# A change to a kernel

A Trainium2 kernel in raw Bass. Each change is traced through the code before it is run; then its result is given, and at the end why.

## The inputs

From the reference program:

~~~python
D_MODEL = 1024
BATCH = 1
SEQ = 512
DEPTH = 1
DEC_BATCH = 1
DEC_SEQ = 64
PAST_LEN = 256
CHUNK = 64
QBLOCK = 128
HEAD_DIM = 64
A_HEADS = 8
A_KV_HEADS = 2
IDX_HEADS = 8
IDX_DIM = 64
B_HEADS = 4
TOPK_MAX = 256
D_FF = -(-8 * D_MODEL // (3 * 256)) * 256
ROPE_THETA = 10000.0
EPS = 1e-6
A_WIDTH = A_HEADS * HEAD_DIM
A_KV_WIDTH = A_KV_HEADS * HEAD_DIM
IDX_Q_WIDTH = IDX_HEADS * IDX_DIM
B_QK_WIDTH = B_HEADS * 2 * HEAD_DIM
B_V_WIDTH = B_HEADS * 2 * HEAD_DIM
IN_SPLITS = (A_WIDTH, A_KV_WIDTH, A_KV_WIDTH, IDX_Q_WIDTH, IDX_DIM, IDX_HEADS,
             B_QK_WIDTH, B_QK_WIDTH, B_V_WIDTH, D_MODEL, D_MODEL)
IN_COLS = sum(IN_SPLITS)
SPLIT_POINTS = tuple(sum(IN_SPLITS[:i + 1]) for i in range(len(IN_SPLITS) - 1))
IDX_SCALE = (IDX_HEADS * IDX_DIM) ** -0.5
ATTN_SCALE = HEAD_DIM ** -0.5
kernel_name = 'hybrid_dsa_diff_stream_encoder_step'
_drawn_inputs = setup_inputs
def setup_inputs(seed: int = 0) -> dict:
    key = jax.random.key(seed)
    ks = jax.random.split(key, 32)
    D = D_MODEL
    def nrm(k, shape, scale):
        return jax.random.normal(k, shape, jnp.float32) * scale
    return {
        'x_prompt': nrm(ks[0], (BATCH, SEQ, D), 1.0),
        'x_sample': nrm(ks[1], (DEC_BATCH, DEC_SEQ, D), 1.0),
        'cache_a_k': nrm(ks[2], (DEPTH, DEC_BATCH, PAST_LEN, A_KV_HEADS, HEAD_DIM), 1.0),
        'cache_a_v': nrm(ks[3], (DEPTH, DEC_BATCH, PAST_LEN, A_KV_HEADS, HEAD_DIM), 1.0),
        'cache_idx_k': nrm(ks[4], (DEPTH, DEC_BATCH, PAST_LEN, IDX_DIM), 1.0),
        'cache_b_k': nrm(ks[5], (DEPTH, DEC_BATCH, PAST_LEN, B_HEADS, 2, HEAD_DIM), 1.0),
        'cache_b_v': nrm(ks[6], (DEPTH, DEC_BATCH, PAST_LEN, B_HEADS, 2 * HEAD_DIM), 1.0),
        'c_prompt': nrm(ks[7], (BATCH, D), 1.0),
        'c_sample': nrm(ks[8], (DEC_BATCH, D), 1.0),
        'w_ada': nrm(ks[9], (DEPTH, D, 6 * D), 0.5 * D ** -0.5),
        'b_ada': nrm(ks[10], (DEPTH, 6 * D), 0.02),
        'g_pre_mix': 1.0 + nrm(ks[11], (DEPTH, D), 0.05),
        'g_post_mix': 1.0 + nrm(ks[12], (DEPTH, D), 0.05),
        'g_pre_ffn': 1.0 + nrm(ks[13], (DEPTH, D), 0.05),
        'g_post_ffn': 1.0 + nrm(ks[14], (DEPTH, D), 0.05),
        'w_in': nrm(ks[15], (DEPTH, D, IN_COLS), D ** -0.5),
        'lam_q1': nrm(ks[16], (DEPTH, HEAD_DIM), 0.1),
        'lam_k1': nrm(ks[17], (DEPTH, HEAD_DIM), 0.1),
        'lam_q2': nrm(ks[18], (DEPTH, HEAD_DIM), 0.1),
        'lam_k2': nrm(ks[19], (DEPTH, HEAD_DIM), 0.1),
        'w_o_a': nrm(ks[20], (DEPTH, A_WIDTH, D), A_WIDTH ** -0.5),
        'w_o_b': nrm(ks[21], (DEPTH, B_V_WIDTH, D), B_V_WIDTH ** -0.5),
        'w_out': nrm(ks[22], (DEPTH, D, D), D ** -0.5),
        'w_gate': nrm(ks[23], (DEPTH, D, D_FF), D ** -0.5),
        'w_up': nrm(ks[24], (DEPTH, D, D_FF), D ** -0.5),
        'w_down': nrm(ks[25], (DEPTH, D_FF, D), D_FF ** -0.5),
    }
def setup_inputs(seed=0):
    import zlib
    import numpy as np
    out = dict(_drawn_inputs(seed))
    spreads = {}
    factors = {'g_post_mix': 3.707, 'g_pre_ffn': 2.902, 'g_post_ffn': 3.882}
    for name, (base, spread) in spreads.items():
        noise = np.random.default_rng([zlib.crc32(name.encode()), seed]).standard_normal(out[name].shape)
        drawn = base * np.exp(spread * noise) if base else spread * noise
        out[name] = __import__('jax').numpy.asarray(drawn.astype(out[name].dtype))
    for name, factor in factors.items():
        out[name] = (out[name] * factor).astype(out[name].dtype)
    return out
~~~

## The kernel

This version passes the check below. Parts that the changes do not touch are left out, as marked.

~~~python
import math
from contextlib import ExitStack
import numpy as np
import concourse.bass as bass
from concourse import mybir
F32 = mybir.dt.float32
F32R = mybir.dt.float32r
ALU = mybir.AluOpType
ACT = mybir.ActivationFunctionType
AX = mybir.AxisListType
P = 128
D = 1024
KC = D // P
NS, NP_ = 64, 512
T = NS + NP_
HALF = T // 2
# ... lines 17 to 19 left out
FF = 2816
FC = FF // P
AW, AKV, IQ, IH = 512, 128, 512, 8
BW = 512
TOPK_P, TOPK_S = min(256, NP_ // 4), min(256, (PAST + NS) // 4)
VW = AKV + BW
VWI = VW + IH
# ... lines 27 to 33 left out
FAR = 1e30
BLK_DOWN = FC // 2
KH = KC // 2
# ... lines 37 to 42 stand in the diff
NMOV = [max(n, 256) for n in NKEY]
NBLK = [-(-n // P) for n in NKEY]
VBLK = [0, 3, 3, 3, 3]
QUSE = [NS, P, P, P, P]
# ... lines 47 to 50 left out
RING, RAW, RAW0 = 3, 3, 7
RAW_A = 6
RAW_V = 7
N_ADA0, N_ADA, QW = 16, 32, 256
# ... lines 55 to 65 left out
    ch += FILL_B + FILL_A
    ch += [("wo", d) for d in range(KC)]
    return ch
# ... lines 69 to 74 stand in the diff
T_MADE = ("T1", "T3", "T2", "T4")
CH = plan()
C_OUT = len(CH)
# ... lines 78 to 80 left out
ROPES = [c for c in CH if c[0] in ("ki", "qi", "kb", "qb", "ka", "qa")]
ROPE_AT = {c: i for i, c in enumerate(ROPES)}
KTILES = [c for c in ROPES if c[0][0] == "k"]
# ... lines 84 to 134 left out
    for _ in rounds:
# ... lines 136 to 186 left out
def build(nc, a, o):
    with ExitStack() as ctx:
        base = -(-nc.sbuf_base // 64) * 64
        at = {"x": base}
        def own_hi_at(a0):
            return -(-(a0 + 2 * KC * T * 4) // 64) * 64
        def sb(name, shape, dt=F32, where=None):
            n = int(np.prod(shape[1:])) * 4
            off = where
            if where is None:
                off = at["x"]
                at["x"] += -(-n // 32) * 32
            assert off + n <= nc.sbuf_usable_end, name
            return nc.alloc_sbuf_tensor_at(name, shape, dt, offset=off), off + n
        cos, _ = sb("cos", [P, T])
        sin, _ = sb("sin", [P, T])
        off_cos, off_sin = base, base + T * 4
        off_cs = at["x"]
        cf, _ = sb("cf", [P, KC, 32])
        row, _ = sb("row", [P, QW])
        ident, _ = sb("ident", [P, P])
        ones, _ = sb("ones", [P, P])
        ada, _ = sb("ada", [P, 48, 2])
        bada, _ = sb("bada", [P, 48, 2])
        gains, _ = sb("gains", [P, 4, KC])
        gs, _ = sb("gs", [P, 2, KC, 2])
        gg, _ = sb("gg", [P, 2, KC, 2])
        ct, _ = sb("ct", [P, KC, 2])
        hmask, _ = sb("hmask", [P, 2])
        wis, _ = sb("wis", [P, 5, IH])
        lam, _ = sb("lam", [P, 3])
        eps, _ = sb("eps", [P, 1])
        nmx, _ = sb("nmx", [P, NU, 2])
        esum, _ = sb("esum", [P, NU, 2])
        rsum, _ = sb("rsum", [P, NU, 2])
        nlr, _ = sb("nlr", [P, 20])
        osq, _ = sb("osq", [P, 20])
        orms, _ = sb("orms", [P, 20])
        top8, _ = sb("top8", [P, 8])
        scratch, _ = sb("scratch", [P, 1])
        shift_g, _ = sb("shift_g", [P, 2])
        shift_u, _ = sb("shift_u", [P, 2])
        raw_off = at["x"]
        raw, _ = sb("raw", [P, RAW, 1024])
        off_whi = at["x"]
        whi, _ = sb("whi", [P, RING, 1024], F32R)
        off_wlo = at["x"]
        wlo, _ = sb("wlo", [P, RING, 1024], F32R)
        h_off = at["x"]
        hh, e1 = sb("hh", [P, KC, T], F32R)
        hl, _ = sb("hl", [P, KC, T], F32R)
# ... lines 238 to 240 left out
        A0 = at["x"]
# ... lines 242 to 245 left out
        oT, _ = sb("oT", [P, KC, T], F32, A0)
# ... lines 247 to 303 left out
        x1, _ = sb("x1", [P, KC, T], F32, A0)
        off_sq1 = -(-(off_oth + 96) // 64) * 64
        sq1, off_ymo = sb("sq1", [P, KC, T], F32, off_sq1)
        ymo, off_hf1 = sb("ymo", [P, KC, T], F32, off_ymo)
# ... lines 308 to 312 left out
        off_r1 = n
        rstd1, n = sb("rstd1", [P, T], F32, n)
        rms1, n = sb("rms1", [P, T], F32, n)
        assert n <= A1
        rstd2, _ = sb("rstd2", [P, T], F32, A1)
        own_hi, off_p1 = sb("own_hi", [P, 1024], F32R, own_hi_at(A0))
        off_own_lo = A1 + 3072
# ... lines 320 to 330 stand in the diff
        assert off_b[3] + KC * HX * 4 <= A0
        SLOT, TB, FT = 512 * 4, KH * HX * 4, T * 4
        off_sraw = A0 + KC * T * 4
        sraw, n = sb("sraw", [P, 4, 1024], F32, off_sraw)
        off_k0 = n
        assert off_k0 + SLOT <= own_hi_at(A0)
        off_k0_lo = off_p1
# ... lines 338 to 340 left out
        off_s = -(-n // 64) * 64
        ssum, off_t2 = sb("ssum", [P, 4, 512], F32, off_s)
        off_t3 = off_sq1
        assert off_t2 + TB <= off_sq1
        off_kk1 = off_t3 + 2 * TB
        assert off_kk1 + 4 * SLOT <= off_ymo
        off_k3 = off_ymo + 3 * TB
# ... lines 348 to 357 left out
        gt, _ = sb("gt", [P, T], F32, off_cos)
# ... lines 359 to 366 left out
        fl = [sb(f"fl{t}", [P, T], F32R, off_f[t])[0] for t in range(FC)]
# ... lines 368 to 370 left out
        fh = [sb(f"fh{t}", [P, T], F32R, places[t // 2][0] + t % 2 * FT)[0] for t in range(FC)]
        FH_AFTER = [places[t // 2][1] for t in range(FC)]
        BD = BLK_DOWN * P * 4
        rawd, n = sb("rawd", [P, 2, BLK_DOWN * P], F32, off_sraw)
        dhi0, n = sb("dhi0", [P, BLK_DOWN * P], F32R, n)
        assert n <= off_k0 + SLOT
        dlo0, n = sb("dlo0", [P, BLK_DOWN * P], F32R, off_kk1)
        assert n <= off_kk1 + 4 * SLOT
        dhi1, n = sb("dhi1", [P, BLK_DOWN * P], F32R, off_s)
# ... lines 380 to 389 stand in the diff
        pj = [pj4[:, 0:2, :], pj4[:, 2:4, :]]
        lg = pb("lg", [P, 2, 512])
        tb = pb("tb", [P, 512])
        pvb = pb("pvb", [P, 512])
        def sem(name):
            return ctx.enter_context(nc.semaphore(name))
        c_in, misc_in, trig_in, vcache_in = sem("c_in"), sem("misc_in"), sem("trig_in"), sem("vcache_in")
        xres_in = sem("xres_in")
        raw0_in = [sem(f"raw0_in{i}") for i in range(RAW0)]
        raw_in = [sem(f"raw_in{i}") for i in range(RAW)]
        rawa_in = [sem(f"rawa_in{i}") for i in range(RAW_A)]
        x_in = [sem(f"x_in{i}") for i in range(2)]
        down_in = [sem(f"down_in{i}") for i in range(2)]
        cache_in = [sem(f"cache_in{i}") for i in range(len(KTILES))]
# ... lines 404 to 410 stand in the diff
        w_hi = sem("w_hi")
        w_lo = sem("w_lo")
        gs_ready, xn_ready, hf_act = sem("gs_ready"), sem("xn_ready"), sem("hf_act")
# ... lines 414 to 416 left out
        down_used = sem("down_used")
        pj_full = sem("pj_full")
        pj_act = sem("pj_act")
# ... lines 420 to 423 left out
        sq_ready, rstd_ready, x1_ready = sem("sq_ready"), sem("rstd_ready"), sem("x1_ready")
# ... lines 425 to 433 left out
                                                sem("o_ready"))
        on_rms, on_ready, osq_ready = sem("on_rms"), sem("on_ready"), sem("osq_ready")
        ot_hi, ot_lo = sem("ot_hi"), sem("ot_lo")
# ... lines 437 to 444 stand in the diff
        sraw_in = [sem(f"sraw_in{i}") for i in range(4)]
        s_ready, st_hi, st_lo, st_full = sem("s_ready"), sem("st_hi"), sem("st_lo"), sem("st_full")
        t_ready, t_hi, t_lo, pads = sem("t_ready"), sem("t_hi"), sem("t_lo"), sem("pads")
# ... lines 448 to 451 left out
        d_hi, d_lo = sem("d_hi"), sem("d_lo")
        first_full, first_out, sg_ready = sem("first_full"), sem("first_out"), sem("sg_ready")
        SCHED = schedule()
        takers = []
        tile_of = {}
# ... lines 457 to 460 left out
        tile("A", "stat0")
        for s in SCHED:
            if s[0] == "end":
                tile("A", s[1])
            elif s[0] == "v":
                tile("A", ("v", s[1]))
            elif s[0] == "otr":
                tile("A" if s[2] in OT_ACT else "D", ("otr", s[2]))
        for d in range(KC):
            tile("D", ("ob", d))
            tile("D", ("oa", d))
        T_OUT = len(takers)
        takers += ["A"] * KC
        T_GU = len(takers)
# ... lines 475 to 481 stand in the diff
        def taken(n, who):
            return takers[:n + 1].count(who)
        def pj_free(pe, n):
            if n >= 2:
                who = takers[n - 2]
                pe.wait_ge(pj_act if who == "A" else pj_dve, taken(n - 2, who))
        SPANS = ((1, 0, NS), (0, NS, T))
        HALF_SPANS = (((1, 0, NS), (0, NS, HALF)), ((0, HALF, T),))
        COLS = (slice(0, HALF), slice(HALF, T))
        S_BANK = (pvb[:, 0:HALF], lg[:, 0, 0:HALF])
        def two(ap):
            return ap.rearrange("p (a b) -> p a b", a=2)
        def pj_view(n):
            return pj[n % 2][:, :, 0:HALF]
# ... lines 496 to 505 left out
        def wait_down(eng, d, k):
            if d >= 0:
                if k == 0:
                    eng.wait_ge(down_used, d + 1)
                else:
                    eng.wait_ge(pj_full, full(T_DN + d))
# ... lines 512 to 516 left out
        def wait_pair_lo(eng, i):
            wait_operand_lo(eng, i, POOL_LO[-1])
            wait_operand_lo(eng, i, N_PROD - 1)
        def wait_down_lo(eng, d, k):
            if d:
# ... lines 522 to 527 stand in the diff
            return N_PROD * i + k + 1
        def operand_free(eng, i, k):
            if i:
                eng.wait_ge(st_full, made(i - 1, k))
            elif k == 0:
                eng.wait_ge(pj_full, full(T_OUT + KC - 1))
# ... lines 534 to 564 left out
            eng.wait_ge(pj_act, taken(tile_of[c], "A"))
# ... lines 566 to 611 left out
        def _(sp):
# ... lines 613 to 688 left out
            for h in range(2):
                sp.dma_start(xres[h][:, :, :], a["xT"][:, :, COLS[h]]).then_inc(xres_in, 16)
            for c in range(C_OUT + 10, C_GU + N_STD):
                load(c)
            for i in range(N_PAIR):
                for m in range(2):
                    if i < 2:
                        sp.wait_ge(pj_full, full(T_OUT + KC - 1))
                    else:
# ... lines 698 to 703 stand in the diff
                        wait_pair_lo(sp, N_PAIR - 2 + k)
                    elif d == 1:
                        sp.wait_ge(d_lo_vec, k + 1)
# ... lines 707 to 716 stand in the diff
                sp.wait_ge(s, 16)
        @block.scalar
        def _(act):
            def hi(c):
# ... lines 721 to 723 left out
                act.activation(parts_of(c)[0], raw_of(c), ACT.Copy).then_inc(w_hi, 1)
            def hi_v(k):
                act.wait_ge(rawv_in[k % RAW_V], 16 * (k // RAW_V + 1))
                act.activation(wv_h[:, k, :], rawv[:, k % RAW_V, :], ACT.Copy).then_inc(wv_hi, 1)
            act.dma_start(ct[:, :, :], a["cT"]).then_inc(c_in, 16)
            for dst, src in ((ident, "ident"), (bada, "bada"), (gains, "gains"), (lamv, "lamv"), (hmask, "hmask")):
                act.dma_start(dst[...], a[src]).then_inc(misc_in, 16)
# ... lines 731 to 733 left out
            def rows(n):
# ... lines 735 to 737 left out
                act.activation(row[:, :], lg[:, n % 2, 0:QW], ACT.Copy).then_inc(ada_sb, 1)
            def rms(tile, dst, n):
                act.wait_ge(pj_full, full(tile))
# ... lines 741 to 743 left out
            def modulate0(kc):
# ... lines 745 to 748 left out
                for w, c0, c1 in SPANS:
                    ins = act.activation(hf0[:, kc % 3, c0:c1], xt[:, kc, c0:c1], ACT.Identity,
                                         bias=ada[:, kc, w:w + 1], scale=gs[:, 0, kc, w:w + 1])
# ... lines 752 to 793 left out
            def rope_split(c):
# ... lines 795 to 798 left out
                if name in KT_AT:
# ... lines 800 to 802 left out
                    dst = kz_of(name)
# ... lines 804 to 835 left out
            for s in SCHED:
# ... lines 837 to 872 left out
                elif s[0] == "exp":
# ... lines 874 to 880 left out
                    for m in range(2):
                        src = lg[:, m, 0:NKEY[t]] if diff else ee[:, u % 3, m, 0:NKEY[t]]
                        ins = act.activation(ee[:, u % 3, m, 0:NKEY[t]], src, ACT.Exp, bias=nmx[:, u, m:m + 1],
                                             scale=-1.0, accum_out=esum[:, u, m:m + 1])
# ... lines 885 to 906 left out
            for d in range(KC):
# ... lines 908 to 911 left out
                act.activation(mh[:, d, :], mt[:, :], ACT.Copy).then_inc(m_hi, 1)
                hi(AT[("wo", d)] + RING)
            def y_tile(n, d, sq):
                act.wait_ge(pj_full, full(n))
                act.activation(two(sq[:, d, :]), pj_view(n), ACT.Square).then_inc(ysq_ready, 1)
                gained(ymo[:, d, :], 0, n, d, 0)
                gained(ymo[:, d, :], 0, n, d, 1).then_inc(pj_act, 1)
            def gained(dst, norm, n, d, h):
                for w, c0, c1 in HALF_SPANS[h]:
                    ins = act.activation(dst[:, c0:c1], pj[n % 2][:, h, c0 - h * HALF:c1 - h * HALF], ACT.Copy,
                                         scale=gg[:, norm, d, w:w + 1])
                return ins
            def rms_half(h):
                act.activation(rms1[:, COLS[h]], S_BANK[h], ACT.Sqrt, bias=eps[:, 0:1], scale=1.0 / D).then_inc(rms_ready, 1)
            def square_free(d):
                if d >= 3:
                    act.wait_ge(acc_ready, N_SUM0 + d - 2)
# ... lines 929 to 947 stand in the diff
                ada_period(KC + d)
                y_tile(T_OUT + d, d, sq1)
                hi(C_OUT + d + RING)
            hi(C_GU + 1)
            ada_period(2 * KC - 1)
            for h in range(2):
                for d in (KC - 2, KC - 1):
                    n = T_OUT + d
                    if h:
                        act.wait_ge(pj_full, full(n))
                    else:
                        act.wait_ge(y7_full, d - KC + 3)
                    act.activation(sq1[:, d, COLS[h]], pj[n % 2][:, h, 0:HALF], ACT.Square).then_inc(ysq_ready, 1)
                    ins = gained(ymo[:, d, :], 0, n, d, h)
                    if h:
                        ins.then_inc(pj_act, 1)
# ... lines 964 to 966 left out
            act.activation(hf1[1][:, :, HALF:HALF + 2], ada[:, 3 * KC:4 * KC, :], ACT.Copy).then_inc(shift_ready, 1)
            act.wait_ge(pads, 1)
            def scaled(h, kc):
                act.wait_ge(x1_ready, h * KC // 2 + kc // 2 + 1)
                for w, c0, c1 in HALF_SPANS[h]:
                    ins = act.activation(hf1[h][:, kc, c0 - h * HALF:c1 - h * HALF], x1[:, kc, c0:c1], ACT.Copy,
                                         scale=gs[:, 1, kc, w:w + 1])
# ... lines 974 to 1037 left out
            def hi_down(d, k):
                act.wait_ge(down_in[k], 16 * (d + 1))
                if d:
                    wait_down(act, d - 1, k)
                else:
                    wait_pair_lo(act, N_PAIR - 1)
                    act.wait_ge(st_full, made(N_PAIR - 1, k))
                act.activation(dhi[k][:, :], rawd[:, k, :], ACT.Copy).then_inc(d_hi, 1)
            def f_whole(t0, t1):
                for t in range(t0, t1):
                    act.wait_ge(f_ready, t + 1)
                    act.wait_ge(st_full, made(N_PAIR - 1, FH_AFTER[t]))
                    act.activation(fh[t][:, :], fx[t][:, :], ACT.Copy).then_inc(f_hi, 1)
# ... lines 1051 to 1064 left out
            hi_down(0, 1)
            f_whole(6, 10)
            silu(N_PAIR - 1)
            f_whole(10, FC)
# ... lines 1069 to 1079 stand in the diff
            pool.memset(ones[:, :], 1.0).then_inc(consts, 1)
            pool.memset(eps[:, :], EPS).then_inc(consts, 1)
            def lo(c):
# ... lines 1083 to 1089 left out
                pool.tensor_tensor(rest, raw_of(c), whole.bitcast(F32), ALU.subtract).then_inc(w_lo, 1)
# ... lines 1091 to 1130 left out
            for i in range(N_PAIR):
                if i:
                    pool.wait_ge(st_full, made(i - 1, 5))
                for k in POOL_LO:
# ... lines 1135 to 1137 left out
                    pool.tensor_tensor(op_lo[k][:, :], src, op_hi[k][:, :].bitcast(F32), ALU.subtract).then_inc(st_lo, 1)
                if i == 0:
                    pool.memset(acc2[:, :], 0.0).then_inc(acc_zero, 1)
                    pool.wait_ge(acc_zero, 2)
            def lo_down(d, k):
# ... lines 1143 to 1145 left out
                pool.tensor_tensor(dlo[k][:, :], rawd[:, k, :], dhi[k][:, :].bitcast(F32), ALU.subtract)\
                    .then_inc(d_lo, 1)
            for d in range(KC - 1):
# ... lines 1149 to 1160 stand in the diff
            def link(ins):
                chain[0] += 1
                ins.then_inc(dve, 1)
# ... lines 1164 to 1174 left out
            def scale0(half):
                v.wait_ge(ada_done, half + 1)
                k0, k1 = 4 * half, 4 * half + 4
                for w in range(2):
                    v.scalar_tensor_tensor(out=gs[:, 0, k0:k1, w], in0=ada[:, KC + k0:KC + k1, w], scalar=1.0,
                                           in1=gains[:, 0, k0:k1], op0=ALU.add, op1=ALU.mult).then_inc(gs_ready, 1)
            def normalise(kc):
                v.tensor_tensor(xt[:, kc, :], xt[:, kc, :], rstd0[:, :], ALU.mult).then_inc(xn_ready, 1)
# ... lines 1183 to 1246 left out
            def rope_lo_part(c):
# ... lines 1248 to 1250 left out
                if name in KT_AT:
                    dst = kz_of(name)
# ... lines 1253 to 1266 left out
            for s in SCHED:
# ... lines 1268 to 1315 left out
                elif s[0] == "qk":
# ... lines 1317 to 1324 left out
                    else:
                        v.wait_ge(tr_ready, sets_before(u - 2))
                        m_ = mb[:, MBOFF[t]:MBOFF[t] + n]
                        for m in range(2):
                            ins = v.tensor_tensor_reduce(out=ee[:, u % 3, m, 0:n], in0=lg[:, m, 0:n], in1=m_, scale=1.0,
                                                         scalar=FAR, op0=ALU.add, op1=ALU.min,
                                                         accum_out=nmx[:, u, m:m + 1])
# ... lines 1332 to 1405 left out
            def product(h, i):
                r2 = rstd1[:, COLS[h]].unsqueeze(1).to_broadcast([P, 2, HALF])
                y2 = ymo[:, 2 * i:2 * i + 2, COLS[h]]
                v.tensor_tensor(y2, y2, r2, ALU.mult).then_inc(yr_ready, 1)
            def residual(h, i):
                v.wait_ge(yr_ready, h * KC // 2 + i + 1)
                v.tensor_tensor(x1[:, 2 * i:2 * i + 2, COLS[h]], ymo[:, 2 * i:2 * i + 2, COLS[h]],
                                xres[h][:, 2 * i:2 * i + 2, :], ALU.add).then_inc(x1_ready, 1)
# ... lines 1414 to 1581 left out
            def down_rest(k):
                v.wait_ge(d_hi, k + 1)
                v.wait_ge(st_full, made(N_PAIR - 1, 2 if k == 0 else 1))
                v.tensor_tensor(dlo[k][:, :], rawd[:, k, :], dhi[k][:, :].bitcast(F32), ALU.subtract).then_inc(d_lo_vec, 1)
# ... lines 1586 to 1588 left out
            combine(N_PAIR - 1)
            rest_of_f(6, 8)
            down_rest(1)
            rest_of_f(8, 14)
# ... lines 1593 to 1609 stand in the diff
            def ada_chunk(k):
                n, kc = divmod(k, KC)
                if k < N_ADA0:
                    pe.wait_ge(raw0_in[k % RAW0], 16 * (k // RAW0 + 1))
# ... lines 1614 to 1700 left out
            for s in SCHED:
# ... lines 1702 to 1764 left out
                elif s[0] == "pv":
# ... lines 1766 to 1771 left out
                    for m in range(1 if diff else 2):
# ... lines 1773 to 1775 left out
                        at_ = m * P
# ... lines 1777 to 1853 left out
            for h in range(2):
                for q in range(2, 4):
# ... lines 1856 to 1862 left out
                    if h:
                        ins.then_inc(pj_full, 1)
# ... lines 1865 to 1867 left out
            def product(i, k):
                wait_operand_lo(pe, i, k)
                bank = (tb, lg[:, 0, :], lg[:, 1, :], pj4[:, 1, :], pj4[:, 2, :], pj4[:, 0, :], pvb)[k]
# ... lines 1871 to 1874 left out
                elif k == 3:
                    pe.wait_ge(pj_dve, taken(T_GU + N_STD - 1, "D"))
                name = PRODUCTS[k][1]
                if i == 0 and name in T_ORDER:
                    pe.wait_ge(t_lo, T_ORDER.index(name) + 1)
                for b in range(KH):
                    for j, (w, x) in enumerate(((op_hi, 0), (op_hi, 1), (op_lo, 0))):
                        ins = mm(bank[:, 0:HX], w[k][:, b * P:(b + 1) * P], moving[name][x][:, b, :],
                                 start=(b == 0 and j == 0), stop=(b == KH - 1 and j == 2))
                ins.then_inc(st_full, 1)
            for i in range(N_PAIR):
# ... lines 1886 to 1905 stand in the diff
                    wait_down_lo(pe, d, k)
                    for b in range(BLK_DOWN):
                        kc = BLK_DOWN * k + b
# ... lines 1909 to 1932 stand in the diff
    pe.matmul(dst, qh[:, q], kt[:, 0, m, k], start=True, stop=False)
    pe.matmul(dst, ql[:, q], kt[:, 0, m, k], start=False, stop=False)
    return pe.matmul(dst, qh[:, q], kt[:, 1, m, k], start=False, stop=True)
# ... lines 1936 to 1945 left out
IN_CHUNKS = ([(("ki", 0), pair(C_KI, C_KI))]
# ... lines 1947 to 1955 left out
def kernel(**inputs):
# ... lines 1957 to 1965 left out
    w_in = x["w_in"][0]
    ws = [chunk(w_in[:, cols]) for _, cols in IN_CHUNKS]
    rows_a = [r for j in range(4) for b in (j, j + 4) for r in range(b * HD, (b + 1) * HD)]
    w_o = _np.concatenate([x["w_o_a"][0][rows_a], x["w_o_b"][0]], axis=0)
    ws += [chunk(w_o[:, d * P:(d + 1) * P]) for d in range(KC)]
    ws += [chunk(x["w_out"][0][:, d * P:(d + 1) * P]) for d in range(KC)]
    for i in range(FC):
        ws += [chunk(x[n][0][:, i * P:(i + 1) * P]) for n in ("w_gate", "w_up")]
# ... lines 1974 to 1979 stand in the diff
    pos = _np.concatenate([PAST + _np.arange(NS), _np.arange(NP_)]).astype(_np.float32)
    half = HD // 2
    inv = (1.0 / (_np.float32(10000.0) ** (_np.arange(half, dtype=_np.float32) / _np.float32(half)))).astype(_np.float32)
    ang = (pos[None, :] * inv[:, None]).astype(_np.float32)
# ... lines 1984 to 1987 left out
    for name, j in KTILES:
        a_, b_ = ck[name] if name in ck else [x["cache_b_k"][0, 0, :, j, m] for m in range(2)]
        both = _np.concatenate([a_, b_], axis=1).T
# ... lines 1991 to 1997 stand in the diff
        "gains": _np.stack([columns(x[n][0]) for n in ("g_pre_mix", "g_post_mix", "g_pre_ffn", "g_post_ffn")], axis=1),
        "lamv": _np.broadcast_to(_np.stack([x[n][0] for n in ("lam_q1", "lam_q2", "lam_k1", "lam_k2")])[None], (P, 4, HD)),
        "hmask": _np.stack([own == 0, own == 1], axis=1).astype(_np.float32),
        "cos": _np.tile(cos, (4, 1)), "sin": _np.concatenate([-sin, -sin, sin, sin], axis=0),
        "ident": _np.eye(P, dtype=_np.float32),
        "cache_k": _np.stack(caches), "cache_v": cv.reshape(2, P, VW).transpose(1, 0, 2),
    }
    arrays = {k: _np.ascontiguousarray(v) for k, v in arrays.items()}
# ... lines 2006 to 2016 stand in the diff
    vs = r["out_v_s"]
    kb = _np.stack([k[KT_AT[("kb", h)]] for h in range(4)], axis=1)
    res = [y[NS:].reshape(1, NP_, D), y[:NS].reshape(1, NS, D)]
# ... lines 2020 to 2024 left out
    return tuple(_np.ascontiguousarray(t) for t in res)
~~~

## The check

Each version is built for the chip and then run in the instruction-level simulator with its race detector on. The run must end, and the outputs must be finite and agree with the reference within bounds. A version can fail by a data race, a semaphore race, a deadlock, NaN or inf, wrong values, a read of memory that it has not written, or a refusal by the build. The simulator fills memory that was never written with NaN and refuses most reads of bytes that still belong to an earlier tile.

## Change 1, to the kernel above

~~~diff
--- before.py
+++ after.py
@@ -37,6 +37,8 @@
 N_STD = 4
 N_PAIR = FC - N_STD // 2
 HX = HALF + 2
+NT = P
+NA = T - NT
 QCOL = [0] + [NS + P * i for i in range(4)]
 KCOL = [0] + [PAST + NS] * 4
 NKEY = [PAST + NS, P, 2 * P, 3 * P, 4 * P]
@@ -69,6 +71,10 @@
 PRODUCTS = (("A11", "B11"), ("S2", "T2"), ("A12", "B21"), ("S1", "T1"), ("S3", "T3"), ("A22", "T4"), ("S4", "B22"))
 POOL_LO = (3, 4, 5)
 HI_FIRST = (0, 3, 4, 5, 1, 2, 6)
+STEP_AFTER = (2, 3, 4, 5, 6, 8, 9, 10, 12, 13)
+N_EARLY = len(STEP_AFTER)
+STEP_SLOT = [j % 3 for j in range(N_EARLY)] + [1, 2, 0, 3, 4, 5, 1, 2, 0, 3, 4, 5]
+STEP_POOL = (15, 17, 19, 21)
 SUMS = ("S1", "S2", "S3", "S4")
 N_PROD = len(PRODUCTS)
 T_ORDER = ("T2", "T1", "T3", "T4")
@@ -320,11 +326,9 @@
         own_lo, n = sb("own_lo", [P, 1024], F32R, off_own_lo)
         assert n <= nc.sbuf_usable_end
         acc1, _ = sb("acc1", [P, T], F32, off_cos)
-        acc2, _ = sb("acc2", [P, T], F32, off_cs + 64)
+        acc2, _ = sb("acc2", [P, NA], F32, off_cs + 64)
         ft, _ = sb("ft", [P, T], F32, off_cos)
         sg, _ = sb("sg", [P, T], F32, off_sin)
-        rms3, _ = sb("rms3", [P, T], F32, off_cos)
-        rstd3, _ = sb("rstd3", [P, T], F32, off_sin)
         off_b = [h_off, h_off + KC * HX * 4, off_l2, off_l2 + KC * HX * 4]
         hh2 = [sb(f"hh2_{h}", [P, KC, HX], F32R, off_b[h])[0] for h in range(2)]
         hl2 = [sb(f"hl2_{h}", [P, KC, HX], F32R, off_b[2 + h])[0] for h in range(2)]
@@ -380,10 +384,27 @@
         dlo1, n = sb("dlo1", [P, BLK_DOWN * P], F32R, n)
         assert n <= off_t2 + TB
         dhi, dlo = [dhi0, dhi1], [dlo0, dlo1]
-        off_y = [raw_off, raw_off + 2 * FT, off_b[1] + TB, off_b[3] + TB]
-        ymix = [sb(f"ymix{i}", [P, 2, T], F32, off_y[i])[0] for i in range(KC // 2)]
-        sq2 = [sb(f"sq2_{i}", [P, T], F32, at_)[0] for i, at_ in enumerate((own_hi_at(A0), off_k0_lo + SLOT, off_k3))]
+        off_y = [raw_off, raw_off + 2 * NA * 4, off_b[1] + TB, off_b[3] + TB]
+        ymix = [sb(f"ymix{i}", [P, 2, NA], F32, off_y[i])[0] for i in range(KC // 2)]
+        ROW = D * 4
+        off_e = off_sraw + 3 * BD
+        off_sq = (off_e + 2 * ROW, off_s + 2 * BD, off_kk1 + BD)
+        assert off_sq[0] + NA * 4 <= off_s and off_sq[1] + NA * 4 <= off_t3 and off_sq[2] + NA * 4 <= off_ymo
+        sq2 = [sb(f"sq2_{i}", [P, NA], F32, off_sq[i])[0] for i in range(3)]
+        rms3, _ = sb("rms3", [P, NA], F32, off_sq[0])
+        off_step = [(raw_off + 4 * NA * 4, off_r1 + 2 * FT), (off_k3, off_cos), (off_e, off_e + ROW),
+                    (off_sraw, off_sraw + ROW), (off_sraw + 2 * ROW, off_sraw + 3 * ROW), (off_s, off_s + ROW)]
+        assert off_step[0][0] + ROW <= off_whi and off_step[0][1] + ROW <= off_own_lo and off_k3 + ROW <= off_hf1
+        assert off_cos + ROW <= off_cs + 64 and off_step[4][1] + ROW <= off_e and off_s + 2 * ROW <= off_s + 2 * BD
+        wt_raw = [sb(f"wt_raw{s}", [P, D], F32, at_[0])[0] for s, at_ in enumerate(off_step)]
+        wt_lo = [sb(f"wt_lo{s}", [P, D], F32R, at_[0])[0] for s, at_ in enumerate(off_step)]
+        wt_hi = [sb(f"wt_hi{s}", [P, D], F32R, at_[1])[0] for s, at_ in enumerate(off_step)]
+        gT, _ = sb("gT", [P, D], F32, off_kk1)
+        ytok, _ = sb("ytok", [P, D], F32, off_step[1][0])
+        junk, _ = sb("junk", [P, 512], F32, off_step[1][1])
+        tstat = top8
         g_raw = nc.dram_tensor("g_raw", (KC, P, 2, T), F32, kind="Internal").ap()
+        g_row = nc.dram_tensor("g_row", (1, P, KC), F32, kind="Internal").ap()
         def pb(name, shape):
             return ctx.enter_context(nc.psum_tensor(name, shape, F32))
         pj4 = pb("pj", [P, 4, 512])
@@ -404,7 +425,6 @@
         k_out = [sem(f"k_out{i}") for i in range(len(KTILES))]
         vp_out, vs_out = sem("vp_out"), sem("vs_out")
         y_out = sem("y_out")
-        y_base = sem("y_base")
         g_out = [sem(f"g_out{i}") for i in range(2)]
         g_in = [sem(f"g_in{i}") for i in range(2)]
         gate_ready = sem("gate_ready")
@@ -437,8 +457,12 @@
         m_ready, m_hi, m_lo = sem("m_ready"), sem("m_hi"), sem("m_lo")
         ysq_ready, acc_ready, acc_zero = sem("ysq_ready"), sem("acc_ready"), sem("acc_zero")
         yr_ready = sem("yr_ready")
-        last_full, last_out = sem("last_full"), sem("last_out")
-        stat3_full, rms3_ready, yr3_ready = sem("stat3_full"), sem("rms3_ready"), sem("yr3_ready")
+        step_hi, step_lo, step_used = sem("step_hi"), sem("step_lo"), sem("step_used")
+        g_row_in = sem("g_row_in")
+        xt_full, xt_out = sem("xt_full"), sem("xt_out")
+        tok_full, tok_sq, tok_y = sem("tok_full"), sem("tok_sq"), sem("tok_y")
+        stat3_full, rms3_ready, yr3_ready, x2_ready = (sem("stat3_full"), sem("rms3_ready"), sem("yr3_ready"),
+                                                       sem("x2_ready"))
         gg_ready = sem("gg_ready")
         f_ready, f_hi, f_lo = sem("f_ready"), sem("f_hi"), sem("f_lo")
         y7_full, stat_full, rms_ready, shift_ready = sem("y7_full"), sem("stat_full"), sem("rms_ready"), sem("shift_ready")
@@ -475,7 +499,6 @@
         takers += ["D"] * N_STD
         T_DN = len(takers)
         takers += ["A"] * KC
-        tile_of["stat3"] = len(takers); takers.append("A")
         N_SUM0 = (KC - 1) + (KC - 2)
         def full(n):
             return n + 1
@@ -522,6 +545,32 @@
                 eng.wait_ge(d_lo, 2 * (d - 1) + k + 1)
             else:
                 eng.wait_ge(d_lo_vec, k + 1)
+        def step_free(eng, j):
+            s = STEP_SLOT[j]
+            last = [m for m in range(j) if STEP_SLOT[m] == s]
+            if last:
+                eng.wait_ge(step_used, last[-1] + 1)
+            elif s < 3:
+                eng.wait_ge(st_full, made(N_PAIR - 1, N_PROD - 1))
+                eng.wait_ge(f_ready, FC)
+            else:
+                eng.wait_ge(d_lo, 2 * (KC - 1))
+                if s == 4:
+                    eng.wait_ge(down_used, KC)
+                elif s == 5:
+                    eng.wait_ge(pj_full, full(T_DN + KC - 1))
+        def step_rest(eng, j):
+            s = STEP_SLOT[j]
+            eng.wait_ge(step_hi, j + 1)
+            return eng.tensor_tensor(wt_lo[s][:, :], wt_raw[s][:, :], wt_hi[s][:, :].bitcast(F32), ALU.subtract)
+        def step_raw_there(eng, j):
+            s = STEP_SLOT[j]
+            eng.wait_ge(raw0_in[s], 16 * (len(range(s, N_ADA0, RAW0)) + STEP_SLOT[:j].count(s) + 1))
+        def wait_step_lo(eng, j):
+            if j in STEP_POOL:
+                eng.wait_ge(d_lo, 2 * (KC - 1) + STEP_POOL.index(j) + 1)
+            else:
+                eng.wait_ge(step_lo, sum(m not in STEP_POOL for m in range(j + 1)))
         def whole(i, k):
             return N_PROD * i + (HI_FIRST.index(k) if i == 0 else k) + 1
         def made(i, k):
@@ -698,6 +747,10 @@
                         wait_pair_lo(sp, i - 2)
                     sp.dma_start(sraw[:, 2 * (i % 2) + m, :], a["w_s"][S_OUT + KC + N_STD + 2 * i + m])\
                       .then_inc(sraw_in[2 * (i % 2) + m], 16)
+            def load_step(j):
+                s = STEP_SLOT[j]
+                step_free(sp, j)
+                sp.dma_start(wt_raw[s][:, :], a["w_t"][j]).then_inc(raw0_in[s], 16)
             for d in range(KC):
                 for k in range(2):
                     if d == 0:
@@ -707,10 +760,24 @@
                     else:
                         sp.wait_ge(d_lo, 2 * (d - 2) + k + 1)
                     sp.dma_start(rawd[:, k, :], a["w_d"][2 * d + k]).then_inc(down_in[k], 16)
-                if d == 2:
-                    for kc in range(KC):
-                        sp.dma_start(o["yT"][kc], x1[:, kc, :]).then_inc(y_base, 16)
-            sp.wait_ge(y_out, 16 * 2 * (KC // 2))
+                    for j in range(N_EARLY):
+                        if STEP_AFTER[j] + 1 == 2 * d + k:
+                            load_step(j)
+            for j in range(N_EARLY, FC):
+                load_step(j)
+                if STEP_SLOT[j] == 4 and j < N_EARLY + 6:
+                    sp.wait_ge(xt_out, 3)
+                    sp.dma_start(g_row[0], orms[:, 0:KC]).then_inc(g_row_in, 16)
+                    sp.wait_ge(g_row_in, 16)
+                    sp.dma_start(gT[:, :], g_row.rearrange("o p k -> o (p k)").to_broadcast([P, D])).then_inc(g_row_in, 16)
+            for i in range(KC // 2):
+                sp.wait_ge(x2_ready, i + 1)
+                for kc in (2 * i, 2 * i + 1):
+                    sp.dma_start(o["yT"][kc], x1[:, kc, 0:NA]).then_inc(y_out, 16)
+            for n in range(2):
+                sp.wait_ge(x2_ready, KC // 2 + n + 1)
+                sp.dma_start(o["y_tok"][:, n * 512:(n + 1) * 512], ytok[:, n * 512:(n + 1) * 512]).then_inc(y_out, 16)
+            sp.wait_ge(y_out, 16 * (KC + 2))
             sp.wait_ge(vp_out, 16)
             sp.wait_ge(vs_out, 16)
             for s in k_out:
@@ -929,19 +996,16 @@
             def f_tile(n, d):
                 act.wait_ge(pj_full, full(n))
                 square_free(d)
-                act.activation(two(sq2[d % 3][:, :]), pj_view(n), ACT.Square).then_inc(ysq_ready, 1)
-                dst = ymix[d // 2][:, d % 2, :]
-                gained(dst, 1, n, d, 0)
-                gained(dst, 1, n, d, 1).then_inc(pj_act, 1)
-            def last_tile(n, d, h):
-                act.wait_ge(last_full, h + 1)
-                square_free(d)
-                act.activation(sq2[d % 3][:, h * HALF:(h + 1) * HALF], pj[n % 2][:, h, 0:HALF], ACT.Square)\
-                   .then_inc(ysq_ready, 1)
-                gained(ymix[d // 2][:, d % 2, :], 1, n, d, h).then_inc(last_out, 1)
-                act.wait_ge(stat3_full, h + 1)
-                act.activation(rms3[:, h * HALF:(h + 1) * HALF], pj[tile_of["stat3"] % 2][:, h, 0:HALF], ACT.Sqrt,
-                               bias=eps[:, 0:1], scale=1.0 / D).then_inc(rms3_ready, 1)
+                act.activation(sq2[d % 3][:, :], pj[n % 2][:, 0, 0:NA], ACT.Square).then_inc(ysq_ready, 1)
+                for w, c0, c1 in ((1, 0, NS), (0, NS, NA)):
+                    ins = act.activation(ymix[d // 2][:, d % 2, c0:c1], pj[n % 2][:, 0, c0:c1], ACT.Copy,
+                                         scale=gg[:, 1, d, w:w + 1])
+                ins.then_inc(pj_act, 1)
+            def step_whole(j):
+                s = STEP_SLOT[j]
+                step_raw_there(act, j)
+                step_free(act, j)
+                act.activation(wt_hi[s][:, :], wt_raw[s][:, :], ACT.Copy).then_inc(step_hi, 1)
             act.activation(scratch[:, 0:1], eps[:, 0:1], ACT.Sqrt)
             act.wait_ge(gg_ready, 2)
             for d in range(KC - 2):
@@ -1069,11 +1133,33 @@
             act.activation(scratch[:, 0:1], eps[:, 0:1], ACT.Sqrt)
             act.wait_ge(gg_ready, 4)
             for d in range(KC - 1):
-                hi_down(d + 1, 0)
-                hi_down(d + 1, 1)
-                f_tile(T_DN + d, d)
-            for h in range(2):
-                last_tile(T_DN + KC - 1, KC - 1, h)
+                for k in range(2):
+                    hi_down(d + 1, k)
+                    if k:
+                        f_tile(T_DN + d, d)
+                    for j in range(N_EARLY):
+                        if STEP_AFTER[j] + 1 == 2 * d + 2 + k:
+                            step_whole(j)
+                if d == 2:
+                    act.wait_ge(xt_full, 1)
+                    for i, bank in enumerate((tb, pvb)):
+                        act.activation(x1[:, KH * i:KH * i + KH, NA:T], bank[:, :].rearrange("t (k p) -> t k p", k=KH), ACT.Copy)\
+                           .then_inc(xt_out, 1)
+                    act.activation(orms[:, 0:KC], gg[:, 1, :, 0], ACT.Copy).then_inc(xt_out, 1)
+            for j in range(N_EARLY, N_EARLY + 5):
+                step_whole(j)
+            f_tile(T_DN + KC - 1, KC - 1)
+            act.wait_ge(stat3_full, 1)
+            act.activation(rms3[:, :], tb[:, 0:NA], ACT.Sqrt, bias=eps[:, 0:1], scale=1.0 / D).then_inc(rms3_ready, 1)
+            for j in range(N_EARLY + 5, FC):
+                step_whole(j)
+            for n in range(2):
+                act.wait_ge(tok_full, n + 1)
+                if n:
+                    act.wait_ge(tok_sq, 1)
+                act.activation(junk[:, :], lg[:, n, :], ACT.Square, accum_out=tstat[:, n:n + 1]).then_inc(tok_sq, 1)
+            act.wait_ge(tok_y, 3)
+            act.activation(tstat[:, 3:4], tstat[:, 2:3], ACT.Sqrt, bias=eps[:, 0:1], scale=1.0 / D).then_inc(rms3_ready, 1)
         @block.gpsimd
         def _(pool):
             pool.memset(cf[:, :, :], 0.0).then_inc(consts, 1)
@@ -1149,12 +1235,8 @@
                 lo_down(d + 1, 0)
                 lo_down(d + 1, 1)
                 squares(1, d, acc2, sq2[d % 3][:, :])
-            pool.wait_ge(y_base, 16 * KC)
-            for h in range(2):
-                for i in range(KC // 2):
-                    pool.wait_ge(yr3_ready, KC // 2 * h + i + 1)
-                    pool.dma_start(o["yT"][2 * i:2 * i + 2, :, COLS[h]].rearrange("k p t -> p k t"), ymix[i][:, :, COLS[h]],
-                                   accum_op=ALU.add).then_inc(y_out, 16)
+            for j in STEP_POOL:
+                step_rest(pool, j).then_inc(d_lo, 1)
         @block.vector
         def _(v):
             chain = [0]
@@ -1593,17 +1675,48 @@
             v.wait_ge(up_ready, N_PAIR)
             f_made(FC - 1, gt, up)
             rest_of_f(14, FC)
-            v.wait_ge(pj_act, taken(T_DN + KC - 2, "A"))
-            for h in range(2):
-                c0, c1 = h * HALF, (h + 1) * HALF
-                v.wait_ge(rms3_ready, h + 1)
-                v.reciprocal(rstd3[:, c0:c1], rms3[:, c0:c1]).then_inc(rstd_ready, 1)
-                v.wait_ge(rstd_ready, 6 + h)
-                v.wait_ge(last_out, h + 1)
-                r2 = rstd3[:, c0:c1].unsqueeze(1).to_broadcast([P, 2, HALF])
-                for i in range(KC // 2):
-                    y2 = ymix[i][:, :, c0:c1]
-                    v.tensor_tensor(y2, y2, r2, ALU.mult).then_inc(yr3_ready, 1)
+            def low(j):
+                step_rest(v, j).then_inc(step_lo, 1)
+            def scaled_y(i):
+                r2 = pvb[:, 0:NA].unsqueeze(1).to_broadcast([P, 2, NA])
+                v.tensor_tensor(ymix[i][:, :, :], ymix[i][:, :, :], r2, ALU.mult).then_inc(yr3_ready, 1)
+            def residual(i):
+                x2 = x1[:, 2 * i:2 * i + 2, 0:NA]
+                v.wait_ge(yr3_ready, i + 1)
+                v.tensor_tensor(x2, ymix[i][:, :, :], x2, ALU.add).then_inc(x2_ready, 1)
+            for j in range(N_EARLY + 5):
+                low(j)
+            v.wait_ge(rms3_ready, 1)
+            v.wait_ge(xt_out, 2)
+            v.reciprocal(pvb[:, 0:NA], rms3[:, :]).then_inc(rstd_ready, 1)
+            v.wait_ge(rstd_ready, 6)
+            v.wait_ge(pj_act, taken(T_DN + KC - 1, "A"))
+            low(16)
+            scaled_y(0)
+            scaled_y(1)
+            low(18)
+            residual(0)
+            scaled_y(2)
+            residual(1)
+            low(20)
+            scaled_y(3)
+            residual(2)
+            residual(3)
+            v.wait_ge(g_row_in, 32)
+            for n in range(2):
+                v.wait_ge(tok_full, n + 1)
+                v.tensor_tensor(ytok[:, n * 512:(n + 1) * 512], lg[:, n, :], gT[:, n * 512:(n + 1) * 512], ALU.mult)\
+                 .then_inc(tok_y, 1)
+            v.wait_ge(tok_sq, 2)
+            v.tensor_tensor(tstat[:, 2:3], tstat[:, 0:1], tstat[:, 1:2], ALU.add).then_inc(tok_y, 1)
+            v.wait_ge(rms3_ready, 2)
+            v.reciprocal(tstat[:, 4:5], tstat[:, 3:4]).then_inc(rstd_ready, 1)
+            v.wait_ge(rstd_ready, 7)
+            v.wait_ge(tok_y, 2)
+            for n in range(2):
+                y = ytok[:, n * 512:(n + 1) * 512].rearrange("t (p k) -> t p k", k=KC)
+                x = x1[:, :, NA + n * NT // 2:NA + (n + 1) * NT // 2].rearrange("t k p -> t p k")
+                v.scalar_tensor_tensor(y, y, tstat[:, 4:5], x, ALU.mult, ALU.add).then_inc(x2_ready, 1)
         @block.tensor
         def _(pe):
             mm = pe.matmul
@@ -1886,20 +1999,28 @@
                 for k in range(N_PROD):
                     product(i, k)
             pe.wait_ge(c21_c22, N_PAIR)
-            def down_block(tile, k, b, h):
-                kc = BLK_DOWN * k + b
-                for w, x in ((dhi, fh), (dhi, fl), (dlo, fh)):
-                    ins = mm(pj[tile % 2][:, h, 0:HALF], w[k][:, b * P:(b + 1) * P], x[kc][:, h * HALF:(h + 1) * HALF],
-                             start=(kc == 0 and w is dhi and x is fh), stop=(kc == FC - 1 and w is dlo))
-                return ins
-            def stat3(h):
+            def step(j):
+                s = STEP_SLOT[j]
+                pe.wait_ge(step_hi, j + 1)
+                wait_step_lo(pe, j)
+                pairs = ((fh, wt_hi), (fh, wt_lo), (fl, wt_hi))
+                order = ([(p_, n) for n in range(2) for p_ in range(3)] if j == FC - 1 else
+                         [(p_, n) for p_ in range(3) for n in range(2)])
+                for p_, n in order:
+                    x, w = pairs[p_]
+                    ins = mm(lg[:, n, :], x[j][:, NA:T], w[s][:, n * 512:(n + 1) * 512], start=(j == 0 and p_ == 0),
+                             stop=(j == FC - 1 and p_ == 2))
+                    if j == FC - 1 and p_ == 2:
+                        ins.then_inc(tok_full, 1)
+                if j < FC - 1:
+                    ins.then_inc(step_used, 1)
+            def stat3():
                 for i, (x, sem_, n) in enumerate(((acc2[:, :], acc_ready, N_SUM0 + KC - 1),
-                                                  (sq2[(KC - 1) % 3][:, :], ysq_ready, 2 * KC + 2 + h))):
+                                                  (sq2[(KC - 1) % 3][:, :], ysq_ready, 2 * KC + 2))):
                     pe.wait_ge(sem_, n)
-                    ins = mm(pj[tile_of["stat3"] % 2][:, h, 0:HALF], ones[:, :], x[:, h * HALF:(h + 1) * HALF],
-                             start=(i == 0), stop=(i == 1))
+                    ins = mm(tb[:, 0:NA], ones[:, :], x, start=(i == 0), stop=(i == 1))
                 ins.then_inc(stat3_full, 1)
-            for d in range(KC - 1):
+            for d in range(KC):
                 tile = T_DN + d
                 pj_free(pe, tile)
                 for k in range(2):
@@ -1909,24 +2030,24 @@
                         if d == 0:
                             pe.wait_ge(f_lo, kc + 1)
                         for w, x in ((dhi, fh), (dhi, fl), (dlo, fh)):
-                            for h in range(2):
-                                ins = mm(pj[tile % 2][:, h, 0:HALF], w[k][:, b * P:(b + 1) * P],
-                                         x[kc][:, h * HALF:(h + 1) * HALF],
-                                         start=(kc == 0 and w is dhi and x is fh), stop=(kc == FC - 1 and w is dlo))
+                            ins = mm(pj[tile % 2][:, 0, 0:NA], w[k][:, b * P:(b + 1) * P], x[kc][:, 0:NA],
+                                     start=(kc == 0 and w is dhi and x is fh), stop=(kc == FC - 1 and w is dlo))
                     ins.then_inc(pj_full if k else down_used, 1)
-            tile = T_DN + KC - 1
-            pj_free(pe, tile)
-            for h in range(2):
-                for k in range(2):
-                    if h == 0:
-                        wait_down_lo(pe, KC - 1, k)
-                    for b in range(BLK_DOWN):
-                        ins = down_block(tile, k, b, h)
-                        if h == 1 and (k, b) == (0, 4):
-                            pj_free(pe, tile_of["stat3"])
-                            stat3(0)
-                ins.then_inc(last_full, 1)
-            stat3(1)
+                    for j in range(N_EARLY):
+                        if STEP_AFTER[j] == 2 * d + k:
+                            if j == 0:
+                                pe.wait_ge(f_ready, FC)
+                            step(j)
+                if d == 1:
+                    for kc in range(KC):
+                        bank = (tb, pvb)[kc // KH]
+                        ins = pe.transpose(bank[:, kc % KH * P:(kc % KH + 1) * P], x1[:, kc, NA:T], ident[:, :])
+                    ins.then_inc(xt_full, 1)
+            for j in range(N_EARLY, FC):
+                step(j)
+                if j == N_EARLY:
+                    pe.wait_ge(xt_out, 2)
+                    stat3()
 def logits(pe, dst, qh, ql, kt, m, t):
     n = NMOV[t]
     q, k = slice(QCOL[t], QCOL[t] + P), slice(KCOL[t], KCOL[t] + n)
@@ -1974,6 +2095,8 @@
     v_cols = [*range(C_VA, C_VA + AKV), *range(C_VB, C_VB + BW), *range(C_WI, C_WI + IH)]
     w_d = _np.stack([chunk(x["w_down"][0][k * BLK_DOWN * P:(k + 1) * BLK_DOWN * P, d * P:(d + 1) * P])
                      for d in range(KC) for k in range(2)])
+    token_cols = _np.arange(D).reshape(KC, P).T.reshape(-1)
+    w_t = x["w_down"][0][:, token_cols].reshape(FC, P, D)
     w_ada = _np.stack([_np.concatenate([x["w_ada"][0][kc * P:(kc + 1) * P, g * P:g * P + QW] for g in cols], axis=1)
                        for cols in ADA_SETS for kc in range(KC)])
     tokens = _np.concatenate([x["x_sample"][0], x["x_prompt"][0]], axis=0)
@@ -1991,7 +2114,7 @@
         caches.append(both[pair(0, HD)])
     cv = _np.concatenate([x["cache_a_v"][0, 0].reshape(PAST, AKV), x["cache_b_v"][0, 0].reshape(PAST, BW)], axis=1)
     arrays = {
-        "w_s": _np.stack(ws), "w_v": w_in[:, v_cols].reshape(KC, P, VWI), "w_ada": w_ada, "w_d": w_d,
+        "w_s": _np.stack(ws), "w_v": w_in[:, v_cols].reshape(KC, P, VWI), "w_ada": w_ada, "w_d": w_d, "w_t": w_t,
         "xT": tokens.T.reshape(KC, P, T).transpose(1, 0, 2),
         "cT": _np.stack([columns(x["c_prompt"][0]), columns(x["c_sample"][0])], axis=2),
         "bada": _np.stack([columns(x["b_ada"][0])] * 2, axis=2),
@@ -2006,11 +2129,11 @@
     nc = _bacc.Bacc("TRN2", target_bir_lowering=False, num_devices=1)
     a = {k: nc.dram_tensor("in_" + k, v.shape, _mybir.dt.from_np(v.dtype), kind="ExternalInput").ap()
          for k, v in arrays.items()}
-    outs = {"yT": (KC, P, T), "kT": (len(KTILES), P, T), "v_p": (P, 4, VW), "v_s": (NS, VW)}
+    outs = {"yT": (KC, P, NA), "y_tok": (NT, D), "kT": (len(KTILES), P, T), "v_p": (P, 4, VW), "v_s": (NS, VW)}
     o = {k: nc.dram_tensor("out_" + k, s, F32, kind="ExternalOutput").ap() for k, s in outs.items()}
     build(nc, a, o)
     r = _run(nc, [{"in_" + k: v for k, v in arrays.items()}], core_ids=[0]).results[0]
-    y = r["out_yT"].reshape(D, T).T
+    y = _np.concatenate([r["out_yT"].reshape(D, NA).T, r["out_y_tok"][:, _np.argsort(token_cols)]], axis=0)
     back = _np.argsort(pair(0, HD))
     k = r["out_kT"][:, back].transpose(0, 2, 1)
     vp = r["out_v_p"].transpose(1, 0, 2).reshape(NP_, VW)
~~~

### Trace

1. The diff in order.
   - Constants: NT=128, NA=448, STEP_AFTER, STEP_SLOT, STEP_POOL.
   - `acc2` becomes [P,448]; `rms3` moves and `rstd3` goes.
   - `ymix`, `sq2`, six `wt_*` slots, `gT`, `ytok`, `junk`, `tstat` and `g_row` are placed.
   - Semaphores: `y_base`, `last_*` go; `step_*`, `xt_*`, `tok_*`, `x2_ready`, `g_row_in` come.
   - SP loads `w_t` and stores the outputs.
   - ACT makes `wt_hi`, copies the transposes and takes the statistics.
   - Pool takes four remainders instead of the accumulating DMA.
   - DVE takes the other remainders and both residuals.
   - PE computes 448 columns the old way and 128 tokens into `lg`, with transposes into `tb`/`pvb`.
   - The host adds `w_t` and reorders columns.

2. Does `acc2` spare `ident`, which is used again now? From `off_cs`: `cf` 0..1024, `row` 1024..2048, `ident` 2048..2560, `ones` 2560..3072. `acc2` is 64..64+1792=1856. The old 2304 bytes would have ended at 2368, inside `ident`. The smaller shape leaves it whole. `wt_hi1` covers 4096 bytes from `off_cos`, and `off_cs` is 4608 on.

3. Layout from `off_sraw`, BD=5632: `rawd` 0..11264, `dhi0` ..16896, slot 2 raw 16896..20992, its hi ..25088, `sq2_0` ..26880. Slot 3 is 0..8192 and slot 4 is 8192..16384, over `rawd` and `dhi0`. Slot 3 waits `d_lo` 14, when Pool has read every later `rawd`. Slot 4 adds `down_used` 8, after the last read of `dhi0`. Slot 5 is over `dhi1`/`dlo1` and waits for tile T_DN+7. Slots 0 to 2 wait for the last product and `f_ready` FC. `raw_off`: two ymix of 3584 bytes, then 7168+4096=11264 of 12288. The `fh` places are in left-out lines; nothing printed puts one into these ranges.

4. Are the `raw0_in` values right? The 16 early chunks over 7 slots give 3, 3, 2, 2, 2, 2 for slots 0..5, which `len(range(s, 16, 7))` reproduces. j=0 waits 64, j=3 waits 80. SP reloads a slot only after `step_used`, which implies the previous load was seen, so two loads of one slot never share the count.

5. First trips, looking for a cycle. SP issues step 0 at 2d+k=3, after `rawd` (1,1). ACT does `hi_down(1,1)`, `f_tile(T_DN)`, then `step_whole(0)`. PE does (1,0), then `step(0)`. None needs step 0 earlier. DVE reaches `low(0)` after `rest_of_f(14, FC)`, which precedes PE's need of `f_lo`. Step 1 on ACT follows `hi_down(2,0)`, which needs PE (1,0), already before step 0. Step 2 follows `hi_down(2,1)` and tile T_DN+1, both complete before PE's (2,0) and step 2.

6. Middle: step 3 reuses slot 0 and waits `step_used` 1. SP issues it at (3,0), ACT at d=2,k=0, PE after (2,1). ACT waits `xt_full` after `f_tile(T_DN+2)`; PE sent that after d=1. No cycle.

7. Last: steps 10..14 use slots 1,2,0,3,4, needing steps 7,8,9 at most. ACT finishes them before `f_tile(T_DN+7)`; PE's step 10 then `stat3` waits `ysq_ready` 18. Squares before: 6+4=10, plus 8 is 18. `acc_ready` is 13+7=20. The `rms3` write over `sq2_0` follows acc 20, so d=6 was read. Step 16 waits `step_lo` 16: 15 from 0..14 plus `low(16)`. Pool adds 15..18 to `d_lo` for 15,17,19,21. DVE's `low(16)` lies after `rms3_ready`, which needs only step 10. SP's `xt_out` 3 comes from d=2. This closes.

8. Can PE write `lg`, `tb`, `pvb` too early? Step 0 waits `f_ready` FC, so each gate and up value has been combined. Transposes come later in PE order. `stat3` into `tb` waits `xt_out` 2, and DVE's reciprocal into `pvb` waits it too. Each step bank starts at j=0,p_=0 once and keeps its bank to itself. 512 fp32 fill exactly one bank, and 448 fit.

9. Do the indices agree? `token_cols[8p+k]=128k+p`. `g_row[p,k]` flattens to 8p+k. ACT stores x1[t,k,NA+p], and DVE views it as t p k, 64 p per half, matching ytok's 512 columns. The gain uses w=0, prompt, right for the last 128 tokens. `argsort` undoes the order. Transposes all finish before `xt_full`, so the overwrite of x1 is ordered.

10. Are `gT`, `ytok` and `junk` free? `gT` over `dlo0` is loaded after `down_used` 8, with `g_row_in` 16 separating the two DMAs; DVE waits 32. `ytok` and `junk` lie on slot 1, last used by step 16, before `tok_full` in PE order. `tstat` columns are written before reads: `tok_sq` 2, `tok_y` 3, `rms3_ready` 2, `rstd_ready` 7. Outputs: 8+2 stores, awaited at 160.

11. Legality: `scaled_y` has one PSUM input and `ytok` one; fp32 writes to PSUM are allowed; Pool touches only SBUF.

12. Do ACT and DVE meet on a bank? `act.activation(junk, lg[:, n, :], ...)` and `v.tensor_tensor(ytok, lg[:, n, :], gT...)` both follow `tok_full` n+1 with no mutual order. The Trainium skill's PSUM page states that even two reads by different engines on one bank and quadrant can collide on silicon. Both are reads, so no value depends on their order. Whether the check counts a read with a read is not settled by the printed lines. This stays open.

13. Weighing: semaphores, slots and indices hold on every schedule traced. The riskiest new access is the pair of unordered reads of `lg`; `tok_full` orders both behind PE's write, and neither writes the bank. It leaves a bank-conflict risk rather than a data dependence. The forecast is a pass, with B as the main alternative.

Verdict before the run: it passes the check (chance of passing: 66 in 100).

### Result

The version failed with a data race.

~~~text
PsumBankConflict: PSUM bank conflict (core 0): Activation READ(lg) and the earlier DVE READ(lg) both use PSUM bank 4, partitions 0-31, and nothing orders them: the earlier instruction is DVE instruction #1053 and engine Activation is only synchronized with DVE instructions through #1049.
Prior Instruction I-5848 : DVE TensorTensor wait:S[tok_full]>=1 out=[dt.float32@ytok_270_set:[[1024, 128], [1, 512]]] in=[dt.float32@lg_set:[[1024, 128], [1, 512]], dt.float32@gT_269_set:[[1024, 128], [1, 512]]] op=AluOpType.mult  update:S[tok_y]++1
Current Instruction I-2732 : ACT Activation wait:S[tok_full]>=1 out=[dt.float32@junk_271_set:[[512, 128], [1, 512]], dt.float32@top8_71_set:[[8, 128], [1, 1]]] in=[dt.float32@lg_set:[[1024, 128], [1, 512]], 0, 1, 0] func=ActivationFunctionType.Square  update:S[tok_sq]++1
~~~

## Trying a fix

Step 12 found this fault: DVE instruction #1053, the `ytok` multiply, and the ACT `junk` square both wait only `tok_full` 1 before reading bank 4. DVE must wait `tok_sq` n + 1; ACT's squares never need `tok_y`, so this order closes both halves.

~~~diff
--- before.py
+++ after.py
@@ -1706,4 +1706,5 @@
             for n in range(2):
                 v.wait_ge(tok_full, n + 1)
+                v.wait_ge(tok_sq, n + 1)
                 v.tensor_tensor(ytok[:, n * 512:(n + 1) * 512], lg[:, n, :], gT[:, n * 512:(n + 1) * 512], ALU.mult)\
                  .then_inc(tok_y, 1)
~~~

Each DVE read of `lg[:, n, :]` now follows ACT's completed square of the same bank, while ACT may read the other bank. ACT's second square follows its own wait for `tok_sq` 1, so the second increment cannot race with DVE's first wait. No cycle arises, because ACT waits for `tok_y` only after both squares. The remaining risk is the tail that the fault hid: the final residual, the stores, and the values themselves. These trace cleanly, so a pass is likely. Chance of passing: 88 in 100.

The patched version passed the check.

The pass confirms that the `tok_sq` wait cures the fault: each shared bank now has ordered readers (no chip ran it). It gives up same-bank overlap and makes the later `v.wait_ge(tok_sq, 2)` redundant. "both wait only `tok_full` 1" is inexact: DVE also waits `v.wait_ge(g_row_in, 32)` earlier, which does not order it behind ACT's square. ACT could instead wait `tok_y` n + 1 before each square.

## Why change 1 failed

The rule is that two engines on one PSUM bank and quadrant need an order between them, reads against reads included; it comes from the Trainium skill's PSUM page. Before the change ACT alone read each down tile, in its square and its gained copy, and DVE multiplied `ymix` in SBUF. That page measured ScalarE and VectorE reads raising the error and returning wrong data, so on a chip the result would be at risk whenever the two overlap.

The trace in hindsight. Step 12 found the exact pair, then went wrong: "Both are reads, so no value depends on their order." The same step had just cited the PSUM page, whose measurements say that colliding readers mostly get wrong data. It also left open whether the check counts a read with a read; the printed check names a data race without saying whether two reads count, but the page's rule includes reads, and that was reason enough to expect a failure. Step 13's "neither writes the bank" is true, but it does not make the pair safe. Though that step called the pair the riskiest new access, treated a certain lack of order as a mere risk and forecast a pass.

One phrase in step 5 is too strong: `hi_down(2,1)` and `f_tile` of T_DN+1 need, of PE's work, only (1,1), and PE's (2,0) waits for neither, so they need not complete before it. They do come before step 2 through `step_hi` 3, so its finding of no cycle stands. Recounted, these deciding points hold: `acc2` ends at 1856 (step 2), `ysq_ready` reaches 18 and `acc_ready` 20 (step 7), and slot 1 is last used by step 16 of the down product while ten stores give 160 (step 10). Step 10's `tok_y` count is right too, but those waits come after the shared reads and protect neither.

To carry over. When a change lets ACT and DVE both consume one matmul result, check that something orders the two readers on each PSUM bank and quadrant that they share. A shared wait on PE's semaphore does not order them, and two reads that overlap can collide.
